# A change to a kernel

A Trainium2 kernel in Tile. Each change is traced through the code before it is run; then its result is given, and at the end why.

## The inputs

From the reference program:

~~~python
D_MODEL = 2048
BATCH = 1
SEQ = 256
DEPTH = 1
POOL_WIDTH = 1024
POOL_GROUPS = 4
POOL_WINDOWS = (2, 4, 8, 16)
POOL_GROUP_DIM = POOL_WIDTH // POOL_GROUPS
CONF_WIDTH = 1024
CONF_KERNEL = 31
SCONV_WIDTH = 1024
SCONV_KERNEL = 3
N_BRANCH = 3
OFF_POOL = POOL_WIDTH
OFF_CONF = OFF_POOL + 2 * CONF_WIDTH
OFF_SCONV = OFF_CONF + 3 * SCONV_WIDTH
D_IN = OFF_SCONV + N_BRANCH * D_MODEL
D_FF = 5504
FFN_KERNEL = 3
EPS = 1e-6
DEPTH_2 = 2
GRID_W = 64
CTX_LEN = 256
HD = 64
H_A = 8
D_A = H_A * HD
H_B = 12
HKV_B = 4
D_B = H_B * HD
KV_B = HKV_B * HD
H_C = 6
NOPE_C = 128
ROPE_DIM = 64
QK_C = NOPE_C + ROPE_DIM
V_C = 128
D_C = H_C * V_C
Q_LORA = 768
KV_LORA = 512
D_MIX = D_A + D_B + D_C
N_IN = 3 * D_A + D_B + 2 * KV_B + Q_LORA + KV_LORA + ROPE_DIM + D_MIX
NA_ROWS = 8
NA_COLS = 16
SW_WINDOW = 128
SW_BLOCK = 128
Q_BLOCK = 128
ROPE_BASE = 10000.0
ADA_SCALE = 0.5
NEG_INF = -1e30
_drawn_inputs = setup_inputs
def setup_inputs(seed=0):
    out = dict(first_inputs(seed))
    for name, value in second_inputs(seed + 1).items():
        if name != "x":
            out[name + "_2"] = value
    return out
def setup_inputs(seed=0):
    import zlib
    import numpy as np
    out = dict(_drawn_inputs(seed))
    spreads = {}
    factors = {'gate_b': 8.0,
     'pool_scale': 2.673,
     'conf_conv_b': 4.894,
     'conf_ln_g': 3.374,
     'conf_ln_b': 8.0,
     'ctx_2': 3.242,
     'norm_w_2': 8.0,
     'b_ada_2': 8.0,
     'qn_a_2': 8.0,
     'kn_a_2': 8.0,
     'rpb_a_2': 8.0,
     'qn_b_2': 8.0,
     'kn_b_2': 8.0,
     'sink_b_2': 8.0,
     'qa_norm_2': 8.0,
     'kva_norm_2': 8.0,
     'w_qb_2': 4.386,
     'qn_c_2': 8.0,
     'kn_c_2': 8.0}
    for name, (base, spread) in spreads.items():
        noise = np.random.default_rng([zlib.crc32(name.encode()), seed]).standard_normal(out[name].shape)
        drawn = base * np.exp(spread * noise) if base else spread * noise
        out[name] = __import__('jax').numpy.asarray(drawn.astype(out[name].dtype))
    for name, factor in factors.items():
        out[name] = (out[name] * factor).astype(out[name].dtype)
    return out
~~~

## The kernel

This version passes the check below. Parts that the changes do not touch are left out, as marked.

~~~python
import contextlib
import itertools
import numpy as np
import concourse.bass as bass
import concourse.tile as tile
from concourse import mybir
F32 = mybir.dt.float32
F32R = mybir.dt.float32r
BF16 = mybir.dt.bfloat16
I32 = mybir.dt.int32
AF = mybir.ActivationFunctionType
OP = mybir.AluOpType
AX = mybir.AxisListType
# ... lines 14 to 20 stand in the diff
NEG = -1e30
VEC1 = [("g1", 16), ("gate_b", 48), ("pool_scale", 8), ("cw", 31 * 8), ("cb", 8), ("lg", 8),
        ("lb", 8), ("sw", 24), ("g2", 16), ("fw", 3 * 86), ("fg", 16)]
VEC2 = [("nw", 16), ("bada", 48), ("qan", 6), ("kvan", 4), ("qna", 1), ("kna", 1), ("qnc", 1), ("knc", 1)]
ROW2 = [("qnb", 64), ("knb", 64), ("qnc", 64), ("knc", 64), ("sink", 12)]
GROUPS = ([(f"a{i}", (0, 1), [(c + 128 * i, 128) for c in (0, 1024, 512)] + [(4096, 64)] * (i == 3)) for i in range(4)]
          + [(f"b{g}", (0,), [(1536 + 192 * g, 192), (2560 + 64 * g, 64), (2304 + 64 * g, 64)]) for g in range(4)]
          + [(f"q{g}", (1,), [(1536 + 384 * g, 384)]) for g in range(2)]
          + [(f"kv{g}", (1,), [(2560 + 128 * g, 128), (2304 + 128 * g, 128)]) for g in range(2)])
def columns(layout):
    at, n = {}, 0
    for name, c in layout:
        at[name] = n
        n += c
    return at, n
def feat(a, n):
    a = np.asarray(a).reshape(-1, n, 128)
    return a.transpose(2, 0, 1).reshape(128, -1)
def ftiles(x):
    return np.ascontiguousarray(x.T.reshape(16, 128, T).transpose(1, 0, 2))
def wtiles(w):
    k, n = w.shape
    return np.ascontiguousarray(w.reshape(k // 128, 128, n // 128, 128).transpose(2, 1, 0, 3))
def wcols(w, cols):
# ... lines 45 to 48 left out
    return np.ascontiguousarray(w.reshape(k // nk, nk, 128, n).transpose(0, 2, 1, 3))
def lay_out(i):
# ... lines 51 to 55 left out
        feat(i["ffn_conv_w"][0], 86), feat(i["final_g"], 16)], axis=1)
    pos = np.arange(1, 17, dtype=np.float32)
    icnt = np.stack([1.0 / np.minimum(pos, float(w)) for w in (2, 4, 8, 16)]).astype(np.float32)
    o["icnt"] = np.broadcast_to(icnt.reshape(1, 64), (128, 64))
    o["ident"] = np.eye(128, dtype=np.float32)
    o["xT"] = ftiles(i["x"][0])
    o["w1in"] = wtiles(i["w_in"][0])
    pw = i["pool_w"][0].reshape(4, 2, 128, 2, 128).transpose(0, 3, 2, 1, 4)
    o["poolw"] = np.ascontiguousarray(pw).reshape(8, 128, 2, 128)
    o["proj"] = np.stack([wtiles(i[n][0]) for n in ("pool_proj", "conf_proj", "sconv_proj")], axis=1)
    o["wo"] = wtiles(i["w_o"][0])
    o["fup"] = wtiles(i["ffn_up"][0])
    o["fdn"] = wtiles(i["ffn_down"][0])
# ... lines 69 to 75 stand in the diff
            feat(i["norm_w_2"][l], 16), feat(i["b_ada_2"][l], 48), feat(i["qa_norm_2"][l], 6),
            feat(i["kva_norm_2"][l], 4), dup(i["qn_a_2"][l]), dup(i["kn_a_2"][l]),
            i["qn_c_2"][l][:128, None], i["kn_c_2"][l][:128, None]], axis=1)
    o["vec2"] = two(vec2)
    o["row2"] = two(lambda l: np.concatenate([
        i["qn_b_2"][l], i["kn_b_2"][l], i["qn_c_2"][l][128:], i["kn_c_2"][l][128:], i["sink_b_2"][l]]))
    for name, layers, cols in GROUPS:
        o["g_" + name] = np.stack([wcols(i["w_in_2"][l], cols) for l in layers])
    o["wcq"] = two(lambda l: wtiles(i["w_in_2"][l][:, 2816:4096]))
    o["wz"] = two(lambda l: wtiles(i["w_in_2"][l][:, 4160:]))
    o["wqb"] = two(lambda l: i["w_qb_2"][l].reshape(3, 2, 128, 3, 384).transpose(3, 0, 2, 1, 4))
    o["wkvb"] = two(lambda l: i["w_kvb_2"][l].reshape(4, 128, 6, 256).transpose(2, 1, 0, 3))
    o["wout"] = two(lambda l: wtiles(i["w_out_2"][l]))
# ... lines 89 to 94 left out
    o["rope"] = rope.reshape(2, 2, 128, 64).transpose(2, 0, 1, 3)
# ... lines 96 to 101 left out
    at = (kr - qr + 7) * 31 + np.clip(kc - qc, -15, 15) + 15
    at = np.where(ok, at, 15 * 31)
    flat = i["rpb_a_2"].reshape(2, 8, 15 * 31)
    flat = np.concatenate([flat, np.full((2, 8, 1), NEG, np.float32)], axis=2)
    o["bias"] = flat[:, :, at].reshape(2, 8, 2, 128, T).transpose(0, 1, 3, 2, 4)
    return {k: np.ascontiguousarray(v, dtype=np.float32) for k, v in o.items()}
class Split:
    def __init__(self, tiles, per):
        self.tiles, self.per = tiles, per
    def h(self, k):
        return self.tiles[k // self.per][:, k % self.per, 0]
    def l(self, k):
        return self.tiles[k // self.per][:, k % self.per, 1]
class Net:
    def __init__(self, tc, aps):
        self.tc, self.nc, self.a = tc, tc.nc, aps
# ... lines 118 to 125 stand in the diff
    def col(self, name, j=0, l=None):
        if l is None:
            c = self.at1[name] + j
            return self.vec1[:, c:c + 1]
        c = self.at2[name] + j
        return self.vec2[:, l, c:c + 1]
    def raw(self, ap):
        nk, nn = ap.shape[1], ap.shape[2]
        raw = self.wp.tile([128, 1024], F32, name="raw", tag="raw", bufs=3)[:, :nk * nn]
        self.nc.sync.dma_start(raw.rearrange("p (k c) -> p k c", c=nn), ap)
        return raw
    def w(self, ap, tok=False):
        nc = self.nc
        nk, nn = ap.shape[1], ap.shape[2]
        at = 32 if tok and nk * nn <= 992 else 0
        with self.tc.high_priority(offset=self.ahead):
            raw = self.loaded.pop(0) if self.loaded else self.raw(ap)
            wh = self.wp.tile([128, 1024], F32R, name="wh", tag="wh", bufs=3)[:, at:at + nk * nn]
            wl = self.wp.tile([128, 1024], F32R, name="wl", tag="wl", bufs=3)[:, at:at + nk * nn]
            nc.scalar.activation(wh, raw, AF.Copy)
            nc.vector.tensor_tensor(out=wl, in0=raw, in1=wh.bitcast(F32), op=OP.subtract)
        self.spend(nk * nn / 960 + 0.06)
        self.mark = wl[:, :1].bitcast(F32)
        return [(wh[:, k * nn:(k + 1) * nn], wl[:, k * nn:(k + 1) * nn]) for k in range(nk)]
    def spend(self, us):
        if self.counting:
# ... lines 152 to 158 stand in the diff
    def bank(self, tag="mm", bufs=None):
        if tag not in self.banks:
            tag = "at"
        return self.pp.tile([128, 512], F32, name=tag, tag=tag, bufs=bufs or self.banks[tag])
    def mm_chunk(self, ps, parts, first, last):
        mm = self.nc.tensor.matmul
        for i, (wh, wl, h, l) in enumerate(parts):
            mm(ps, wh, h, start=first and i == 0, stop=False)
            mm(ps, wh, l, start=False, stop=False)
        for i, (wh, wl, h, l) in enumerate(parts):
            mm(ps, wl, h, start=False, stop=last and i == len(parts) - 1)
    def mm_tok(self, ps, parts, first, last):
        mm = self.nc.tensor.matmul
        for i, (h, l, wh, wl) in enumerate(parts):
            mm(ps, h, wh, start=first and i == 0, stop=False)
            mm(ps, l, wh, start=False, stop=False)
        for i, (h, l, wh, wl) in enumerate(parts):
            mm(ps, h, wl, start=False, stop=last and i == len(parts) - 1)
    def feat_steps(self, ps, ap, xs, nk, start=0, end=None):
        for k0 in range(start, end or nk, 8):
# ... lines 179 to 181 left out
            self.earn((k1 - k0) * 0.32)
# ... lines 183 to 188 left out
    def job(self, name, steps, us):
        def f():
            self.results[name] = yield from steps
        self.jobs.append([name, f(), us])
    def step(self):
        while self.jobs:
# ... lines 195 to 198 left out
            self.jobs.pop(0)
        return None
    def result(self, name, keep=False):
        while any(j[0] == name for j in self.jobs):
            self.step()
        return self.results[name] if keep else self.results.pop(name)
    def weave(self, steps, own):
        for us in steps:
            total = sum(j[2] for j in self.jobs)
            self.fill(us * total / max(own, us))
            own -= us
    def fill(self, us):
        self.due += us
        while self.due > 0:
            got = self.step()
            if got is None:
                self.due = 0.0
                break
            self.due -= got
    def tmp(self, n=T, name="tmp", bufs=None):
# ... lines 219 to 224 stand in the diff
        v, y, a = (self.small(n, f"rs{c}") for c in "vya")
        if scale is None:
            v = ss
        else:
            nc.vector.tensor_scalar(v, ss, scale, eps, op0=OP.mult, op1=OP.add)
        nc.vector.tensor_scalar(y.bitcast(I32), v.bitcast(I32), 1, None, op0=OP.arith_shift_right)
        nc.vector.tensor_scalar(y.bitcast(I32), y.bitcast(I32), -1, 0x5f3759df, op0=OP.mult, op1=OP.add)
        nc.vector.tensor_scalar(v, v, -0.5, None, op0=OP.mult)
        for i in range(3):
            nc.vector.tensor_tensor(out=a, in0=y, in1=y, op=OP.mult)
            nc.vector.tensor_tensor(out=a, in0=a, in1=v, op=OP.mult)
            nc.vector.scalar_tensor_tensor(out if i == 2 else y, a, 1.5, y, op0=OP.add, op1=OP.mult)
    def token_sums(self, acc):
        n = acc.shape[1] // 128
        ps = self.bank("st")
# ... lines 240 to 243 left out
    def to_rows(self, cols, name="R"):
        nc, n = self.nc, cols.shape[1]
        ps = self.bank("st")
        for c in range(n):
            nc.tensor.matmul(ps[:, c * 128:(c + 1) * 128], cols[:, c:c + 1].to_broadcast([128, 128]),
                             self.ident, start=True, stop=True)
        R = self.st.tile([128, T], F32, name=name, tag="rows", bufs=2)[:, :n * 128]
# ... lines 251 to 258 left out
    def sumsq(self, acc, src, first, scale=1.0):
        nc = self.nc
        if first:
            nc.scalar.activation(acc, src, AF.Square, scale=scale)
        else:
            sq = self.tmp(name="sq")
            nc.scalar.activation(sq, src, AF.Square, scale=scale)
            nc.vector.tensor_tensor(out=acc, in0=acc, in1=sq, op=OP.add)
    def split2(self, h, l, src, scale=None, bias=None):
        nc = self.nc
        if bias is not None:
            nc.scalar.activation(h, src, AF.Identity, bias=bias)
            nc.vector.scalar_tensor_tensor(l, src, bias, h.bitcast(F32), op0=OP.add, op1=OP.subtract)
        elif scale is not None:
            nc.scalar.activation(h, src, AF.Identity, scale=scale)
            nc.vector.scalar_tensor_tensor(l, src, scale, h.bitcast(F32), op0=OP.mult, op1=OP.subtract)
        else:
            nc.scalar.activation(h, src, AF.Copy)
            nc.vector.tensor_tensor(out=l, in0=src, in1=h.bitcast(F32), op=OP.subtract)
    def split(self, xs, k, src, scale=None, bias=None):
        self.split2(xs.h(k), xs.l(k), src, scale, bias)
    def transpose(self, out, src):
        self.nc.tensor.transpose(out, src, self.ident)
    def later(self, n):
# ... lines 283 to 326 stand in the diff
        nc.gpsimd.dma_start(c, self.a["crow"].rearrange("v (k p) -> (v k) p", p=128))
        nc.scalar.activation(th, c, AF.Tanh, scale=0.5)
        nc.vector.scalar_tensor_tensor(th, th, 1.0, c, op0=OP.add, op1=OP.mult)
        nc.vector.tensor_scalar(th, th, 0.5, None, op0=OP.mult)
        nc.gpsimd.dma_start(self.silu.rearrange("v (k p) -> (v k) p", p=128), th)
    def block1(self):
        nc, a = self.nc, self.a
        col = self.col
        xt = [self.px.tile([128, 4, T], F32, name="x", tag="x", bufs=4) for _ in range(4)]
        x = [xt[k // 4][:, k % 4] for k in range(16)]
        with self.tc.high_priority(offset=3000):
            for q, (j, k) in enumerate(((8, 0), (8, 8), (16, 0), (None, None))):
                nc.sync.dma_start(xt[q], a["xT"][:, 4 * q:4 * q + 4])
                if j:
                    self.loaded.append(self.raw(a["w1in"][j][:, k:k + 8]))
            nc.scalar.dma_start(self.vec1, a["vec1"])
            nc.scalar.dma_start(self.ident, a["ident"])
        def slot(shape, dt=F32, name="slot"):
            t = self.big.tile([128, 4096], dt, name=name, tag="slot", bufs=5)
# ... lines 346 to 368 left out
                nc.scalar.activation(cacc[:, j], v[:, j], AF.Identity, bias=col("cb", j), scale=col("cw", 30 * 8 + j))
            for s in range(5 * n + 1, 5 * n + 6):
                nc.vector.scalar_tensor_tensor(cacc[:, j, s:], v[:, j, :T - s], col("cw", (30 - s) * 8 + j),
                                               cacc[:, j, s:], op0=OP.mult, op1=OP.add)
        for j in range(8):
            pv = proj_in(8 + j)
            pg = proj_in(16 + j)
            if j == 0:
                acc = self.tmp(name="acc")
                for k in range(16):
                    self.sumsq(acc, x[k], k == 0)
                R = self.rnorm_rows(acc, D, "R1")
                nc.gpsimd.tensor_copy(self.vec2[:, 0, :1], self.mark)
                nc.scalar.dma_start(self.vec2, a["vec2"].rearrange("l p c -> p l c"))
                self.silu_rows()
                self.rate = 0.88
            g = scaled(pg)
            nc.scalar.activation(g, g, AF.Sigmoid)
            t = scaled(pv)
            nc.vector.tensor_tensor(out=v[:, j], in0=t, in1=g, op=OP.mult)
            self.spend(1.0)
            self.urgent += [(1.5, lambda j=j, n=n: conv(j, n)) for n in range(6)]
        bra = bsplit("bra")
        def mixed(g, xp):
            for j in range(2):
                ps = self.bank()[:, :T]
                self.feat_out(ps, a["poolw"][2 * g + j], xp, 2)
                self.split(bra, 2 * g + j, ps, col("pool_scale", 2 * g + j))
            self.spend(0.8)
        xp = None
        pooled = self.big.tile([128, 4096], F32, name="pooled", tag="slot", bufs=5)
# ... lines 400 to 403 left out
        for g in range(4):
# ... lines 405 to 410 left out
            src, dst, step = u, s0, 1
            for _ in range(g + 1):
                nc.vector.tensor_tensor(out=dst[:, :, 8:], in0=src[:, :, 8:], in1=src[:, :, 8 - step:8 + T - step],
                                        op=OP.add)
                src, dst, step = dst, (s1 if dst is s0 else s0), step * 2
            w = 2 << g
            nc.vector.tensor_tensor(out=src[:, :, 8:7 + w], in0=src[:, :, 8:7 + w],
                                    in1=icnt[:, g, None, :w - 1].to_broadcast([128, 2, w - 1]), op=OP.mult)
            nc.vector.tensor_scalar(src[:, :, 7 + w:], src[:, :, 7 + w:], 1.0 / w, None, op0=OP.mult)
            nc.vector.tensor_tensor(out=src[:, :, 8:], in0=src[:, :, 8:], in1=u[:, :, 8:], op=OP.subtract)
            self.spend(2.5 + g)
            xp = Split([self.ht.tile([128, 3, 2, T], F32R, name="pooled", tag="ht")], 3)
            for j in range(2):
                self.split(xp, j, src[:, j, 8:])
# ... lines 425 to 443 left out
        for f in range(16):
# ... lines 445 to 450 left out
            if f == 2:
                while self.urgent:
                    self.urgent.pop(0)[1]()
# ... lines 454 to 491 left out
        hid = Split([slot([8, 2, T], F32R, "hid") for _ in range(5)]
                    + [self.ht.tile([128, 3, 2, T], F32R, name="hid5", tag="ht")], 8)
# ... lines 494 to 498 left out
        r = self.rnorm(acc, D)
        ready += [up(43), up(1)]
        R = self.to_rows(r, "R2")
        for j in range(43):
            ys = []
            for h in range(2):
                ps = ready.pop(0) if ready else up(43 * h + j)
# ... lines 506 to 508 left out
                ys.append(o)
            s = self.tmp()
            nc.scalar.activation(s, ys[0], AF.Silu)
            nc.vector.tensor_tensor(out=ys[1], in0=ys[1], in1=s, op=OP.mult)
            self.split(hid, j, ys[1])
            self.spend(2.8)
        xsc = xsplit("xsc")
        acc = self.st.tile([128, 2, T], F32, name="acc", tag="acc", bufs=1)
        for f in range(16):
            ps = self.bank()[:, :T]
            self.feat_out(ps, a["fdn"][f], hid, 43)
            nc.vector.tensor_tensor(out=x[f], in0=x[f], in1=ps, op=OP.add)
            self.sumsq(acc[:, 0], x[f], f == 0)
            self.sumsq(acc[:, 1], x[f], f == 0, col("fg", f))
# ... lines 523 to 528 stand in the diff
            if f in (8, 10):
                next(ctx)
                self.spend(6)
            if f == 11:
                self.run(ctx)
                self.spend(10)
        return xt, acc, xsc
    def norm_conv(self, v, c):
        nc = self.nc
        half = (slice(0, 4), slice(4, 8))
        wide = lambda row: row[:, None, :].to_broadcast([128, 4, T])
        def total(x):
            out = self.tmp()
# ... lines 542 to 548 left out
        mps = self.bank("st")
        nc.tensor.matmul(mps[:, :T], self.ones.to_broadcast([128, 128]), lsum, start=True, stop=True)
        mean = self.tmp()
        nc.scalar.mul(mean, mps[:, :T], 1.0 / 1024)
        for h in half:
            nc.vector.tensor_tensor(out=c[:, h], in0=c[:, h], in1=wide(mean), op=OP.subtract)
# ... lines 555 to 561 left out
        for h in half:
            nc.vector.tensor_tensor(out=c[:, h], in0=c[:, h], in1=wide(RL), op=OP.mult)
# ... lines 564 to 570 left out
    def mod_ready(self, l):
        nc = self.nc
        g = self.cr.tile([128, 2, 16], F32, name="gain", tag=f"gain{l}", bufs=1)
        nw = self.vec2[:, l, self.at2["nw"]:self.at2["nw"] + 16]
        for v in range(2):
            nc.vector.scalar_tensor_tensor(g[:, v], self.mod[l][:, v, 16:32], 1.0, nw, op0=OP.add, op1=OP.mult)
        self.gain[l] = g
    def modulate(self, xs, k, src, gain, R, shift):
        t = self.tmp(name="h")
        self.nc.vector.scalar_tensor_tensor(t, src, gain, R, op0=OP.mult, op1=OP.mult)
        self.split(xs, k, t, bias=shift)
    def ctx_in(self, xsc):
        nc, l = self.nc, 0
# ... lines 584 to 603 stand in the diff
        s, r = self.small(4, "s34"), self.small(4, "r34")
        r3, r4 = r[:, :2], r[:, 2:]
        nc.vector.tensor_scalar(s, self.token_sums(acc.rearrange("p s t -> p (s t)")), 1.0 / D, None, op0=OP.mult)
        nc.vector.tensor_scalar(s[:, :2], s[:, :2], EPS, None, op0=OP.add)
        nc.vector.scalar_tensor_tensor(s[:, 2:], s[:, :2], EPS, s[:, 2:], op0=OP.mult, op1=OP.add)
        self.rsqrt(r, s)
        R = self.to_rows(r4, "R4")
        g = self.small(16, "g34")
        nc.vector.tensor_tensor(out=g, in0=self.gain[l][:, 0], in1=self.vec1[:, self.at1["fg"]:self.at1["fg"] + 16],
                                op=OP.mult)
        nc.vector.tensor_copy(self.r3, r3)
        nc.vector.tensor_copy(self.fg, self.vec1[:, self.at1["fg"]:self.at1["fg"] + 16])
        for k in range(0, 16, 4):
            nc.gpsimd.dma_start(self.xo[:, k:k + 4], x[k // 4])
        self.xl = self.lat_split()
        for k in range(16):
            yield
            self.modulate(self.xl, k, x[k // 4][:, k % 4], g[:, k:k + 1], R, self.mod[l][:, 0, k:k + 1])
    def ctx_split(self):
        return Split([self.p1.tile([128, 8, 2, T], F32R, name="xc", tag="xs", bufs=2) for _ in range(2)], 8)
    def lat_split(self):
        return Split([self.xlp.tile([128, 2, 2, T], F32R, name="xl", tag="xl", bufs=8) for _ in range(8)], 2)
    def group(self, l, name, toks, handler, ctx_from=0):
# ... lines 627 to 630 left out
        for c in range(nch):
            w = self.w(ap[c], tok=True)
            for t in toks:
                xs = self.xl if t < 2 else self.xc
# ... lines 635 to 641 left out
                if t % 2:
                    us = nk * 6 * (n - c0) / 2400
                    self.earn(us)
                    yield us
    def rope_tables(self, row, scale, name):
        nc = self.nc
        w = self.sm.tile([128, 64], F32, name="rw", tag="rw", bufs=2)
        nc.vector.tensor_scalar(w, row, scale, None, op0=OP.mult)
        cosw = self.sm.tile([128, 4, 64], F32, name="cosw", tag="cosw", bufs=2)
        sinw = self.sm.tile([128, 2, 64], F32, name="sinw", tag="sinw", bufs=2)
        nc.vector.tensor_tensor(out=cosw[:, :2], in0=self.rope[:, 0], in1=w[:, None, :].to_broadcast([128, 2, 64]),
                                op=OP.mult)
        nc.vector.tensor_copy(cosw[:, 2:], w[:, None, :].to_broadcast([128, 2, 64]))
# ... lines 655 to 661 left out
    def rotate(self, x, tab):
# ... lines 663 to 666 left out
        nt, nh = x.shape[1], x.shape[2]
# ... lines 668 to 671 left out
        r = self.sm.tile([128, 2, 3, 64], F32, name="rot", tag="rot", bufs=1)[:, :, :nh]
        parts = lambda a: a.rearrange("p n (a b c) -> p n a b c", b=2, c=16)
        for t in range(2):
            sv = sinw[:, t].rearrange("p (a b c) -> p a b c", b=2, c=16)
            for b in range(2):
                nc.vector.tensor_tensor(out=parts(r[:, t])[:, :, :, b], in0=parts(x[:, t])[:, :, :, 1 - b],
                                        in1=sv[:, None, :, b].to_broadcast([128, nh, 2, 16]), op=OP.mult)
        nc.vector.tensor_tensor(out=x, in0=x, in1=cosw[:, :nt, None, :].to_broadcast([128, nt, nh, 64]), op=OP.mult)
        nc.vector.tensor_tensor(out=x[:, :2], in0=x[:, :2], in1=r, op=OP.add)
    def head_sums(self, ss, src, n, d):
        nc = self.nc
        sq = self.tmp(512, "sq")[:, :n * d].rearrange("p (n d) -> p n d", d=d)
        nc.scalar.activation(sq, src, AF.Square)
# ... lines 685 to 699 left out
    def stack_query(self, q, scale=None, qs=None):
# ... lines 701 to 704 left out
        nc.vector.tensor_copy(dup[:, :nq], q[:, :, None, :].to_broadcast([128, nq, 2, 64]))
# ... lines 706 to 711 left out
    def attend(self, l, scores, v, dv, out, bias=None, band=False, sink=None, early=False):
# ... lines 713 to 715 left out
        def prob():
            return self.sm.tile([128, 512], F32, name="p", tag="p", bufs=3)
# ... lines 718 to 733 left out
        def weights_ctx():
# ... lines 735 to 738 left out
            if sink is not None:
                nc.vector.tensor_tensor(out=nmax[:, 2:], in0=nmax[:, 2:], in1=sink[1].to_broadcast([128, 2]), op=OP.min)
# ... lines 741 to 744 left out
        def turned(p):
# ... lines 746 to 748 left out
            pt = self.sm.tile([128, 512], F32, name="pt", tag="pt", bufs=2)
# ... lines 750 to 796 left out
        nc.vector.tensor_tensor(out=out, in0=o, in1=rec[:, :nq, None].to_broadcast([128, nq, dv]), op=OP.mult)
# ... lines 798 to 800 left out
    def scores2(self, qs, kt):
        def f(ps, qt, lo, hi, last):
            mm = self.nc.tensor.matmul
            for i in range(2):
                mm(ps, qs[:, i, qt * 128:(qt + 1) * 128], kt[:, lo:hi], start=i == 0, stop=last and i == 1)
        return f
    def proj(self, l, kind, i, nh, nk):
        nc = self.nc
        nq = 2 if l else 4
        last = kind == "a" and i == 3
        n = nh + 2 * nk + last
# ... lines 812 to 814 left out
        ss = self.st.tile([128, 4, 7], F32, name="ssab", tag="ssab", bufs=2)[:, :, :n]
# ... lines 816 to 819 left out
        if last:
            kpe = self.sm.tile([128, 4, 64], F32, name="kpe", tag="kpe", bufs=1)
        if l and nk and nh:
            nc.gpsimd.memset(ss[:, 2:, :nh], 1.0)
        def keep(t, ps):
# ... lines 825 to 830 left out
            if last:
# ... lines 832 to 836 left out
        nt = len(toks)
        t, u = (self.small(nt * n, x) for x in ("rsq", "rsp"))
        view = lambda a: a.rearrange("p (a b) -> p a b", b=n)
        nc.vector.tensor_copy(view(t), ss[:, :nt])
        if last:
            sspe = self.st.tile([128, 4], F32, name="sspe", tag="sspe", bufs=1)
# ... lines 843 to 848 left out
        for x, c in ((k, nh + nk), (q, 0)):
# ... lines 850 to 852 left out
            nc.vector.tensor_tensor(out=x, in0=x, in1=r[:, :x.shape[1], c:c + m, None].to_broadcast(list(x.shape)),
# ... lines 854 to 857 left out
    def heads_ab(self, l):
# ... lines 859 to 864 left out
        def load(unit):
            kind, i, h = unit
            if h or (kind, i) in group:
                return
            ot = self.ab.tile([128, 4, 192], F32, name="oab", tag="ot", bufs=2)
            if kind == "b" and l:
                if i % 2 == 0:
                    for name in ("kv", "q"):
                        group[name] = self.result(f"{name}{i // 2}")
                    stack[unit] = group["kv"][3]
                kv, kt = group["kv"][0], group["kv"][2]
                q = group["q"][1][:, :, i % 2 * 3:i % 2 * 3 + 3]
                group[kind, i] = kv[:, :, i % 2 * 64:i % 2 * 64 + 64], q, kt[:, i % 2], ot
            else:
                v, q, kt, stack[unit] = self.result(f"{kind}{i}")
                group[kind, i] = v, q, (kt if kind == "a" else kt[:, 0]), ot
        def query(unit):
            kind, i, h = unit
            q = group[kind, i][1]
            if unit in stack:
                yield from stack.pop(unit)
# ... lines 886 to 892 left out
        load(units[0])
        self.rate = RATES[l][0]
        def head(unit):
# ... lines 896 to 898 left out
            qs, bias = ready.pop(unit)
# ... lines 900 to 912 left out
        ahead = 0
        for n, unit in enumerate(units):
            for us in itertools.islice(run, lead - ahead):
                yield us
            for u in units[n + 1:n + 3]:
                load(u)
# ... lines 919 to 925 left out
            at = 6 if nq == 4 else 3
            ahead = 0
            for i, us in enumerate(run):
                yield us
                while ahead < lead and ahead < lead - (at - 1 - i):
                    yield next(following)
                    ahead += 1
            run = following
    def proj_c(self, l):
        nc = self.nc
        nq = 2 if l else 4
        r = self.st.tile([128, 2, 4], F32, name="rc", tag="rcc", bufs=1)
        r2 = self.st.tile([128, 2, 4], F32, name="r2", tag="r2c", bufs=1)
        parts = {}
        kpe, sspe = self.kpe
        def norm(i, acc, n):
            nt = acc.shape[1] // 128
            self.rsqrt(r[:, i, :nt], self.token_sums(acc), 1.0 / n)
            nc.vector.tensor_tensor(out=r2[:, i, :nt], in0=r[:, i, :nt], in1=r[:, i, :nt], op=OP.mult)
        for name, j0, n, vec, nt in (("ckv", 6, 4, "kvan", 4), ("cq", 0, 6, "qan", nq)):
            acc = self.tmp(512, "acc")
            tiles = []
            for j in range(n):
                ps = self.bank()
                for k0 in (0, 8):
                    w = self.w(self.a["wcq"][l, j0 + j][:, k0:k0 + 8])
                    for i, (wh, wl) in enumerate(w):
                        k = k0 + i
                        for m, (wp, pt) in enumerate(((wh, "h"), (wh, "l"), (wl, "h"))):
                            for s in range(nt // 2):
                                xs = self.xc if s else self.xl
                                x = xs.h(k) if pt == "h" else xs.l(k)
# ... lines 958 to 964 stand in the diff
                if j == 0:
                    nc.scalar.activation(acc[:, :nn], ps[:, :nn], AF.Square)
                else:
                    sq = self.tmp(512, "sq")
                    nc.scalar.activation(sq[:, :nn], ps[:, :nn], AF.Square)
                    nc.vector.tensor_tensor(out=acc[:, :nn], in0=acc[:, :nn], in1=sq[:, :nn], op=OP.add)
                tiles.append(t)
            parts[name] = tiles
            if name == "ckv":
                norm(1, acc, 512)
                self.rotate(kpe, self.rope_tables(self.row("knc", 64), 1.0, "kc"))
        return parts["cq"], parts["ckv"], r, r2, kpe, sspe, lambda: norm(0, acc[:, :nn], 768)
    def heads_c(self, l, pc):
# ... lines 978 to 984 left out
        qs, ks, vs, parts = {}, {}, {}, {}
        def products(banks, src, w, k0, first, last, nt, done):
            n = 0
            for t in range(nt):
                sl = slice(t * 128, (t + 1) * 128)
                self.mm_tok(banks[t], [(src[k][:, 0, sl], src[k][:, 1, sl], wh, wl) for k, (wh, wl) in enumerate(w, k0)],
                            first, last)
                if last:
                    done(t)
                n = w[0][0].shape[1]
            self.earn(len(w) * 3 * nt * n / 2400)
        def project_kv(h):
            parts[h] = self.p1.tile([128, 4, 2, 512], F32R, name="work", tag="xs", bufs=2)
# ... lines 998 to 1010 left out
        def norm_q(g):
            qh = qs[g].rearrange("p t (h d) -> p t h d", d=192)
            ss, rs = self.small(2 * nq, "ssq"), self.small(2 * nq, "rsq")
# ... lines 1014 to 1016 left out
            wide = lambda a: a[:, 0, :nq, None].to_broadcast([128, nq, 2])
            nc.vector.tensor_tensor(out=view(ss), in0=view(ss), in1=wide(r2), op=OP.mult)
            self.rsqrt(rs, ss, 1.0 / 192)
            nc.vector.tensor_tensor(out=view(rs), in0=view(rs), in1=wide(r), op=OP.mult)
            nc.vector.tensor_tensor(out=qh, in0=qh, in1=view(rs)[:, :, :, None].to_broadcast([128, nq, 2, 192]), op=OP.mult)
            self.rotate(qh[:, :, :, 128:], tab)
        def norm_k(h):
# ... lines 1024 to 1030 left out
            nc.vector.tensor_tensor(out=kn, in0=kn, in1=rt[:, :, None].to_broadcast([128, 4, 128]), op=OP.mult)
            hl = parts[h][:, 2, 0].rearrange("p (t s d) -> p t s d", s=2, d=64)
            kp = self.tmp(256, "kp").rearrange("p (t d) -> p t d", d=64)
            nc.vector.tensor_tensor(out=kp, in0=kpe, in1=rs[:, :, None].to_broadcast([128, 4, 64]), op=OP.mult)
            self.split2(hl[:, :, 0], hl[:, :, 1], kp)
        def turn(h):
            work = parts[h]
# ... lines 1038 to 1056 left out
        def scores(work):
            kn, qn, qr, kr = work[:, 0], work[:, 1], work[:, 2], work[:, 3, 0]
            def f(ps, qt, lo, hi, last):
# ... lines 1060 to 1065 left out
                mm(ps, qr[:, 1, c], kr[:, lo:hi], start=False, stop=last)
# ... lines 1067 to 1078 left out
        for h in range(6):
            v = vs[h]
            if h == 4:
                self.ys = Split([self.ab.tile([128, 2, 2, T], F32R, name="ys", tag="cq", bufs=6) for _ in range(6)]
                                + [self.xlp.tile([128, 2, 2, T], F32R, name="ys", tag="xl", bufs=8) for _ in range(2)], 2)
# ... lines 1084 to 1088 left out
            for i, _ in enumerate(self.attend(l, scores(parts[h]), lambda t: v[:, t], 128, ot, early=True)):
# ... lines 1090 to 1108 left out
    def mix(self, merge):
        gates = self.jobs.pop(0)[1] if self.jobs else iter(())
# ... lines 1111 to 1119 left out
    def gates(self, l, s, fs):
        nc = self.nc
        for f in fs:
            ps = self.bank()[:, :T]
            yield from self.feat_steps(ps, self.a["wz"][l, f], self.xc if s else self.xl, 16)
            th = self.sm.tile([128, T], F32, name="z", tag="z", bufs=2)
# ... lines 1126 to 1130 left out
    def merge(self, l, s, ys, chunks):
        nc = self.nc
        def load(c):
            if s:
                y, z = (self.sm.tile([128, 512], F32, name="ym", tag=x, bufs=n) for x, n in (("p", 3), ("pt", 2)))
            else:
                yz = self.px.tile([128, 2, 512], F32, name="yz", tag="ckv", bufs=4)
                y, z = yz[:, 0], yz[:, 1]
            y, z = (a.rearrange("p (t c) -> p t c", t=2) for a in (y, z))
            nc.gpsimd.dma_start(z, self.zd[l][:, s, 2 * c:2 * c + 2])
            n = 128 if s == 0 and c == 7 else T
            nc.gpsimd.dma_start(y[:, :, :n], self.od[l][s * T:s * T + T, c * T:c * T + n].rearrange("(t p) c -> p t c", p=128))
            return y, z
        loaded = load(chunks[0])
        yield 0.0
        for c, following in zip(chunks, list(chunks[1:]) + [None]):
            y, z = loaded
            if following is not None:
                loaded = load(following)
            for j in range(2):
                tp = self.bank("tp")
                for t in range(2):
                    src = self.kept[:, t] if s == 0 and 2 * c + j == 15 else y[:, t, j * 128:(j + 1) * 128]
                    self.transpose(tp[:, t * 128:(t + 1) * 128], src)
# ... lines 1155 to 1158 left out
    def out_proj(self, l, s, ys, resid, handler, between=None):
        first = []
        if between is not None:
            for f in range(3):
                first.append((f, self.bank()[:, :T]))
# ... lines 1164 to 1166 left out
        for f in range(16):
            ps = first[f][1] if first[f:] else self.bank()[:, :T]
            yield from self.feat_steps(ps, self.a["wout"][l, f], ys, 16, 8 if first[f:] else 0)
            handler(f, ps, self.mod[l][:, s, 32 + f:33 + f], resid(f))
# ... lines 1171 to 1173 left out
    def layer(self, l):
        src = self.a["row2"]
        self.rows2 = self.sm.tile([128, 268], F32, name="rows2", tag="rows2", bufs=1)
        self.nc.sync.dma_start(self.rows2, bass.AP(tensor=src.tensor, offset=src.offset + l * 268, ap=[[0, 128], [1, 268]]))
        self.nsink = self.small(12, "nsink")
        self.nc.vector.tensor_scalar(self.nsink, self.row("sink", 12), -1.0, None, op0=OP.mult)
        self.rate, self.turns = 0.0, 2
        with self.phase("ab"):
# ... lines 1182 to 1184 left out
            if l:
                self.job("q0", self.proj(l, "q", 0, 6, 0), 15.4)
                while self.jobs:
# ... lines 1188 to 1197 left out
            fs = range(PRE[l], 8 if l else 16)
            self.job("z", self.gates(l, 1 - l, fs), 5.13 * len(fs))
            self.weave(self.heads_ab(l), 68 if l else 105)
            while self.jobs:
                self.step()
        self.turns, self.rate = 1, RATES[l][1]
        with self.phase("c"):
            pc = self.proj_c(l)
            fs = [14, 15, *range(8 if l else 0, 14)]
            self.job("zl", self.gates(l, 0, fs), 5.1 * len(fs))
            self.heads_c(l, pc)
            while self.jobs:
                self.step()
            self.later(len(self.tasks) - (0 if l else self.left))
            self.rate = RATES[l][2]
            last = self.merge(l, 0, self.ys, [7])
            next(last)
            if l == 0:
                self.out_layer0(last)
            else:
                self.run(self.out_proj(1, 0, self.ys, self.resid(self.x1), self.done, last))
    @contextlib.contextmanager
    def phase(self, name):
        pool = lambda n, **k: self.tc.tile_pool(name=n, bufs=1, reuse_waits="tile", **k)
        with pool("l" + name, side="left") as self.px, pool("r" + name, side="right") as self.ab:
            yield
    def block2(self):
        nc = self.nc
        self.counting, self.credit = False, 0.0
        self.plan = ((9, 4, 4, 0.6, 5), (6, 3, 3, 0, 4))
        tasks, gates = self.modulation_tasks(1)
        self.tasks += tasks
        self.left = len(tasks)
        self.layer(0)
        self.tasks += gates
# ... lines 1233 to 1237 left out
    def out_layer0(self, last):
        nc = self.nc
        sums = self.st.tile([128, 2, T], F32, name="acc", tag="acc", bufs=1)
        ysc, streams = self.ctx_split(), []
        for s, src in ((0, self.xo), (1, self.a["ctxT"])):
# ... lines 1243 to 1255 left out
            steps = self.out_proj(0, s, ysc if s else self.ys, self.resid(src), done, None if s else last)
            self.weave(steps, 82)
            if s == 0:
                self.result("merge")
                self.later(len(self.tasks))
                self.mod_ready(1)
            R = self.rnorm_rows(sq, D, f"Rn{s}")
            xs = self.ctx_split() if s else self.lat_split()
            for k in range(16):
                self.modulate(xs, k, xn[k // 4][:, k % 4], self.gain[1][:, s, k:k + 1], R, self.mod[1][:, s, k:k + 1])
            streams.append(xs)
            if s == 0:
                for i in range(4):
                    nc.gpsimd.dma_start(self.x1[:, 4 * i:4 * i + 4], xn[i])
        self.xl, self.xc = streams
    def resid(self, src):
        piece = {}
        def f(k):
            if k % 2 == 0:
                piece[0] = self.tmp(512, "xr").rearrange("p (k t) -> p k t", t=T)
                self.nc.sync.dma_start(piece[0], src[:, k:k + 2])
# ... lines 1277 to 1283 stand in the diff
    n = Net(tc, aps)
    n.mod, n.gain = {}, {}
    def pool(es, name, **k):
        return es.enter_context(tc.tile_pool(name=name, bufs=1, **k))
    with contextlib.ExitStack() as es:
        right = dict(side="right", reuse_waits="tile")
        n.cp, n.wp, n.st, n.cr, n.p1 = (pool(es, x, side="left") for x in ("cp", "wp", "st", "cr", "p1"))
        dr = pool(es, "dr", space=DRAM)
        n.r3, n.fg = (n.cr.tile([128, c], F32, name=x) for x, c in (("r3", 2), ("fg", 16)))
        n.xo, n.x1 = (dr.tile([128, 16, T], F32, name=x) for x in ("xo", "x1"))
        n.od = [dr.tile([512, D], F32, name=f"od{l}") for l in range(2)]
        n.zd = [dr.tile([128, 2, 16, T], F32, name=f"zd{l}") for l in range(2)]
        n.cr.tile([128, 16], F32, name="pad", tag="pad")
        n.at1, n1 = columns(VEC1)
        n.at2, n2 = columns(VEC2)
        n.atr, _ = columns(ROW2)
        n.vec2 = n.cp.tile([128, 2, n2], F32, name="vec2")
        n.ident = n.cp.tile([128, 128], F32, name="ident")
        n.ones = n.cp.tile([128, 1], F32, name="ones")
        nc.gpsimd.memset(n.ones, 1.0)
        n.silu = dr.tile([2, D], F32, name="silu")
        ex = contextlib.ExitStack()
# ... lines 1306 to 1321 stand in the diff
        lat = n.lat_in(x, acc)
        for i, _ in enumerate(n.gates(0, 1, range(PRE[0]))):
            for _ in range(2 if i else 0):
                next(lat, None)
        for _ in lat:
            pass
        ex.close()
        n.sm.tile([128, 48], F32, name="pad", tag="pad")
        n.rope = n.sm.tile([128, 2, 2, 64], F32, name="rope", bufs=1)
        nc.sync.dma_start(n.rope, aps["rope"])
        n.identr = n.sm.tile([128, 128], F32R, name="identr", bufs=1)
        nc.vector.tensor_copy(n.identr, n.ident)
        n.band = n.sm.tile([128, 2, 128], F32R, name="band", bufs=1)
# ... lines 1335 to 1338 left out
def kernel(**inputs):
# ... lines 1340 to 1349 left out
    return np.ascontiguousarray(y.transpose(2, 1, 0).reshape(1, T, D))
~~~

## The check

Each version is built for the chip and then run in the instruction-level simulator with its race detector on. The run must end, and the outputs must be finite and agree with the reference within bounds. A version can fail by a data race, a semaphore race, a deadlock, NaN or inf, wrong values, a read of memory that it has not written, or a refusal by the build. The simulator fills memory that was never written with NaN and refuses most reads of bytes that still belong to an earlier tile. Tile gives a tile its slot at its first write; tiles of one tag take their slots in the order in which the code first writes them, while other ready work may be reordered; a deadlock over slots is found when the kernel is built.

## Change 1, to the kernel above

~~~diff
--- before.py
+++ after.py
@@ -14,7 +14,7 @@
 PSUM = bass.MemoryType.PSUM
 DRAM = bass.MemoryType.DRAM
 PRE = (6, 2)
-RATES = ((0.53, 0.45, 0.4), (0.3, 0.3, 0.5))
+RATES = ((0.3, 0.25, 0.25), (0.2, 0.2, 0.3))
 T = 256
 D = 2048
 EPS = 1e-6
@@ -69,7 +69,7 @@
     o["ctxT"] = ftiles(i["ctx_2"][0])
     o["crow"] = np.stack([i["c_2"][0], i["c_ctx_2"]])
     two = lambda f: np.stack([f(l) for l in range(2)])
-    o["wada"] = two(lambda l: i["w_ada_2"][l].reshape(4, 512, 24, 2, 128).transpose(2, 0, 4, 3, 1))
+    o["wada"] = two(lambda l: i["w_ada_2"][l].reshape(2, 1024, 48, 128).transpose(0, 2, 3, 1))
     def vec2(l):
         dup = lambda a: np.concatenate([a, a]).reshape(128, 1)
         return np.concatenate([
@@ -118,8 +118,8 @@
         self.tasks, self.urgent = [], []
         self.credit, self.rate = 0.0, 0.0
         self.ahead = 400
-        self.floor, self.deep = 0, 5
         self.loaded = []
+        self.raws, self.follow = [], True
         self.jobs, self.results = [], {}
         self.counting = True
         self.due = 0.0
@@ -152,7 +152,7 @@
             self.credit -= us
     def earn(self, us):
         self.credit = min(self.credit + us * self.rate, 4.0)
-        while self.credit > 0 and (self.urgent or len(self.tasks) > self.floor):
+        while self.credit > 0 and (self.urgent or self.tasks):
             cost, f = (self.urgent or self.tasks).pop(0)
             f()
             self.credit -= cost
@@ -219,6 +219,8 @@
         tag = f"tmp{n}"
         return self.sm.tile([128, n], F32, name=name, tag=tag, bufs=bufs or self.tmps[tag])
     def small(self, n, name, bufs=2):
+        if name in ("rsv", "rsy", "rsa", "rsq", "rsp"):
+            return self.st.tile([128, 28], F32, name=name, tag=name, bufs=3)[:, :n]
         return self.st.tile([128, n], F32, name=name, tag=f"s_{name}{n}", bufs=bufs)
     def rsqrt(self, out, ss, scale=None, eps=EPS):
         nc, n = self.nc, out.shape[1]
@@ -283,44 +285,50 @@
         for _ in range(min(n, len(self.tasks))):
             self.tasks.pop(0)[1]()
     def mod_tile(self, name):
-        return self.mp.tile([128, 512], F32, name=name, tag="rawm", bufs=self.deep)
-    def modulation(self, l, parts, last):
+        return self.wp.tile([128, 1024], F32, name=name, tag="rawm", bufs=2)
+    def modulation(self, l, last):
         nc = self.nc
         mod = self.cr.tile([128, 2, 48], F32, name="mod", tag=f"mod{l}", bufs=1)
-        crow, raws = [None], []
+        crow = [None]
         def rows(q):
-            c = self.cr.tile([128, 2, 512], F32, name="crow", tag="crow", bufs=1)
+            c = self.cr.tile([128, 2, 1024], F32, name="crow", tag="crow", bufs=1)
             src = self.silu
-            nc.gpsimd.dma_start(c, bass.AP(tensor=src.tensor, offset=src.offset + q * 512,
-                                         ap=[[0, 128], [D, 2], [1, 512]]))
+            nc.gpsimd.dma_start(c, bass.AP(tensor=src.tensor, offset=src.offset + q * 1024,
+                                         ap=[[0, 128], [D, 2], [1, 1024]]))
             crow[0] = c
         def load(q, f, wait=False):
             raw = self.mod_tile("rawm")
             if wait:
                 nc.gpsimd.tensor_copy(raw[:, :1], self.mark)
-            nc.gpsimd.dma_start(raw, self.a["wada"][l, f // 2, q, :, f % 2])
-            raws.append(raw)
+            nc.gpsimd.dma_start(raw, self.a["wada"][l, q, f])
+            self.raws.append(raw)
         def dots(q, f, follow):
-            raw = raws.pop(0)
+            if not self.raws:
+                load(q, f)
+            raw = self.raws.pop(0)
             for v in range(1 if last and f >= 32 else 2):
-                junk = self.cr.tile([128, 512], BF16, name="junk", tag="junk", bufs=1)
+                junk = self.cr.tile([128, 1], BF16, name="junk", tag="junk", bufs=1).to_broadcast([128, 1024])
                 m = mod[:, v, f:f + 1]
                 nc.vector.tensor_tensor_reduce(
                     out=junk, in0=raw, in1=crow[0][:, v], op0=OP.mult, op1=OP.add,
                     scale=1.0, scalar=self.col("bada", f, l) if q == 0 else m, accum_out=m)
-            if follow:
+            if follow and self.follow:
                 load(*follow)
         lists = []
         for fs in ((0, 32), (32, 48)):
-            order = [(q, f) for q in range(4) for f in range(*fs)]
-            ahead = 4
-            tasks = [(0.0, lambda at=at: load(*at, wait=True)) for at in order[:ahead]]
-            for (q, f), follow in zip(order, order[ahead:] + [None] * ahead):
+            order = [(q, f) for q in range(2) for f in range(*fs)]
+            tasks = [(0.0, lambda at=order[0]: load(*at, wait=True))]
+            for (q, f), follow in zip(order, order[1:] + [None]):
                 if f == fs[0]:
-                    tasks += [(0.0, lambda q=q: rows(q)), (7.0, lambda: None)]
-                tasks.append((0.7 if last and f >= 32 else 1.35, lambda q=q, f=f, follow=follow: dots(q, f, follow)))
+                    tasks += [(0.0, lambda q=q: rows(q)), (6.0, lambda: None)]
+                tasks.append((1.25 if last and f >= 32 else 2.5, lambda q=q, f=f, follow=follow: dots(q, f, follow)))
             lists.append(tasks)
         return mod, lists
+    def drain(self):
+        self.follow = False
+        while self.raws:
+            self.tasks.pop(0)[1]()
+        self.follow = True
     def silu_rows(self):
         nc = self.nc
         c, th = (self.tmp(name=x)[:32, :128] for x in ("c", "cth"))
@@ -523,6 +531,7 @@
             self.spend(1.2)
             if f == 8:
                 self.later(len(self.tasks) - self.left)
+                self.drain()
                 self.rate = 0.0
                 self.mod_ready(0)
                 ctx = self.ctx_in(xsc)
@@ -584,20 +593,20 @@
         acc = self.tmp(name="acc")
         def piece(q):
             t = self.mod_tile("xc").rearrange("p (k t) -> p k t", t=T)
-            nc.sync.dma_start(t, self.a["ctxT"][:, 2 * q:2 * q + 2])
+            nc.sync.dma_start(t, self.a["ctxT"][:, 4 * q:4 * q + 4])
             return t
-        for q in range(8):
+        for q in range(4):
             t = piece(q)
-            for k in range(2):
+            for k in range(4):
                 self.sumsq(acc, t[:, k], q == 0 and k == 0)
         yield
         r = self.rnorm(acc, D)
         yield
         R = self.to_rows(r, "Rc")
-        for q in range(8):
+        for q in range(4):
             t = piece(q)
-            for k in range(2):
-                f = 2 * q + k
+            for k in range(4):
+                f = 4 * q + k
                 self.modulate(xsc, f, t[:, k], self.gain[l][:, 1, f:f + 1], R, self.mod[l][:, 1, f:f + 1])
     def lat_in(self, x, acc):
         nc, l = self.nc, 0
@@ -958,7 +967,8 @@
                                 first = k == 0 and m == 0
                                 nc.tensor.matmul(ps[:, s * T:(s + 1) * T], wp, x, start=first and s == 0,
                                                  stop=k == 15 and m == 2, skip_group_check=True)
-                    self.earn(1.28 * nt)
+                    if j < n - 1:
+                        self.earn(1.28 * nt)
                 t = (self.px if name == "ckv" else self.ab).tile([128, 2, 512], F32R, name=name, tag=name, bufs=n)
                 nn = nt * 128
                 self.split2(t[:, 0, :nn], t[:, 1, :nn], ps[:, :nn], self.col(vec, j, l))
@@ -1277,7 +1287,7 @@
             return piece[0][:, k % 2]
         return f
     def modulation_tasks(self, l):
-        self.mod[l], lists = self.modulation(l, None, l == 1)
+        self.mod[l], lists = self.modulation(l, l == 1)
         return lists
 def net_kernel(tc, aps, stage=2):
     nc = tc.nc
@@ -1306,16 +1316,15 @@
         n.px = pool(ex, "px", side="left")
         n.vec1 = n.px.tile([128, n1], F32, name="vec1")
         with contextlib.ExitStack() as e2:
-            n.big, n.sm, n.ht, n.mp = (pool(e2, x, side="right") for x in ("big", "sm1", "ht", "mp1"))
+            n.big, n.sm, n.ht = (pool(e2, x, side="right") for x in ("big", "sm1", "ht"))
             n.pp = pool(e2, "pp1", space=PSUM)
             n.banks = {"mm": 7, "st": 1}
             n.tmps = {"tmp256": 7}
             n.tasks, deferred = n.modulation_tasks(0)
-            n.left = n.floor = len(deferred)
+            n.left = len(deferred)
             n.tasks += deferred
             x, acc, n.xc = n.block1()
-        n.floor, n.deep = 0, 4
-        n.xlp, n.sm, n.mp = (pool(es, x, **right) for x in ("xl", "sm2", "mp2"))
+        n.xlp, n.sm = (pool(es, x, **right) for x in ("xl", "sm2"))
         n.pp = pool(es, "pp2", space=PSUM, reuse_waits="tile")
         n.banks = {"mm": 4, "at": 3, "o": 1}
         n.tmps = {"tmp256": 2, "tmp512": 2}
~~~

### Trace

1. The hunks in order.
   - `RATES` is lowered.
   - `wada` becomes [layer, q(2), f(48), 128, 1024].
   - `floor`/`deep` go; `raws` moves onto the object, and a flag `self.follow` is added.
   - `earn` loses its floor.
   - `small` pools five names into one 28-wide tile per name, 3 slots.
   - `mod_tile` moves to `wp`, tag `rawm`, 2 slots of 4 KiB.
   - `modulation` works on 1024-long rows, with `junk` a broadcast [128,1], load-ahead 1, and a new `drain`.
   - Block 1 calls `drain` at f == 8.
   - `ctx_in` uses four pieces of 4 chunks.
   - `proj_c` skips `earn` for the last j.
   - Pools `mp1`/`mp2` go.

2. Weight layout. `reshape(2, 1024, 48, 128).transpose(0, 2, 3, 1)` puts element [q, f, p, r] at input row q·1024+r and output column f·128+p. The load `self.a["wada"][l, q, f]` is [128,1024], equal to the tile. `rows(q)` starts at `q * 1024`, takes 1024 values and steps `D` = 2048 between the two vectors, so crow[:, v, r] is vector v at q·1024+r. Row halves match. Each half is added once: q = 0 starts from `bada`, q = 1 from `m`. Indices close.

3. Do the FIFO entries stay paired with their (q, f)? First list: the load task gives raws = [(0,0)]. `rows(0)`, a delay, then dots(0,0) pops it and loads (0,1). A middle trip, dots(0,31), loads (1,0). Then `rows(1)` runs, and dots(1,0) pops its own tile. The last, dots(1,31), has follow None and leaves raws empty. The second list begins with its own load (0,32). Since `raws` is shared by both layers, an overlap would mispair, but tasks are appended in sequence and each list ends empty. Pairing holds.

4. Can two `rawm` slots deadlock? dots(0,0) reads slot A; the follow load writes B. dots(0,1) reads B; its follow load needs A, released by dots(0,0), already earlier on VectorE. At the half change, load (1,0) needs the slot of (0,30), then `rows(1)` needs the only `crow` slot, released by dots(0,31). That instruction needs the older crow and raw, both issued earlier on the gpsimd queue. Every wait points backwards.

5. With the floor gone, may the deferred list start inside block 1 and hold a slot that `ctx_in` needs? Yes, it may start: `earn` now runs all tasks. At f == 8, `self.later(len(self.tasks) - self.left)` then has a zero or negative count; `range(min(n, ...))` is empty. Next comes `self.drain()`. With one raw pending, it pops tasks until dots consumes it; `self.follow = False` prevents a new load. If the pending load came before `rows`, the pops run rows, the delay and then dots. raws is empty afterwards and `follow` is True again. The next dots finds nothing and does `load(q, f)` itself with its own q, f, then loads its follow. The pairing survives the break.

6. Could tasks take `rawm` tiles between the context pieces after that? `self.rate = 0.0` follows `drain`; a credit that `earn` left at or below zero with tasks pending cannot rise. `ctx_in` thus runs alone on the tag. Its pieces: q = 0 loads chunks 0..3, q = 3 chunks 12..15, as 4·256 = 1024 columns. Each piece is read before the next but one needs its slot. `f = 4 * q + k` covers 0..15 in both passes. If the first list is unfinished, `later` runs exactly its remainder, so columns 0..31 exist for `mod_ready(0)`.

7. First writers. `vec2` and the silu rows are written at j == 0 before `self.rate = 0.88`; the order of calls keeps the tasks after them. `load(wait=True)` reads `self.mark`, the newest `wl`, still live. Self-loads read no mark. The GpSimd write of one column, then the DMA over it, is a tracked write-after-write dependency on one tile.

8. The operand `junk`: [128,1] bf16 broadcast to 1024, a step-0 write by VectorE. The Trainium skill describes writes counted against the destination pattern: 1024 elements are produced and 1024 are promised. It warns of repeated destinations for a DMA; this is an engine write whose value is never read. The useful result goes through `accum_out`, and the ALU is fp32. `self.ones.to_broadcast` shows the method exists on a tile. A two-byte element at an aligned address is legal. No failure follows from the lines.

9. `small` at 28 wide: is any request wider? `proj` asks nt·n with `ss` declared [128, 4, 7], so at most 28; `norm_q` asks 2·nq ≤ 8; `lat_in` 2. `norm_conv`'s request, if any, is left out. Can three shared slots lock? `rsv/rsy/rsa` are used up inside one `rsqrt` call. `rsq`/`rsp` in `proj` belong to the phase "ab" jobs, run head first one at a time; `norm_q` uses its own at once in phase "c". A fourth live tile does not arise. With `scale` None, the `rsv` tile is never written, so takes no slot.

10. `proj_c`: skipping `earn` on the last j only delays tasks. Before `out_layer0` the call `later(len(self.tasks) - self.left)` finishes layer 0's deferred gates; `self.later(len(self.tasks))` precedes `mod_ready(1)`; layer 1's `later` clears the rest. Lower rates therefore cannot leave a modulation column unwritten.

11. Space. Per partition, block 1: `rawm` +8 KiB, `crow` +4 KiB, `mp1` −10 KiB, `junk` about −1 KiB: near +1 KiB. Afterwards `mp2` gave 8 KiB, so near +3 KiB. The five shared tags take 5·3·112 = 1680 bytes unpadded and replace many per-width tags. The whole total cannot be formed from the printed lines.

12. Weighing: no certain fault stands. The riskiest new access is the `rawm` slot shared by `ctx_in` and modulation, closed by `drain` and the zero rate. Remaining doubts are the step-0 output and the unformed space total. The forecast is a pass.

Verdict before the run: it passes the check (chance of passing: 80 in 100).

### Result

The version was refused by the build.

~~~text
AssertionError: ISA TENSOR_TENSOR_REDUCE output 0 (junk_4688): the access pattern [[1, 128], [0, 1024]] ([step, count] pairs, steps in elements) names some elements more than once. No semaphore wait can go between two writes of one instruction, and bass does not define which of them stays (an accumulating DMA loses additions). Name each element once, or split the instruction into several, each waiting for the one before to complete.
  line 182, in feat_steps: self.earn((k1 - k0) * 0.32)
  line 157, in earn: f()
  line 324, in <lambda>: tasks.append((1.25 if last and f >= 32 else 2.5, lambda q=q, f=f, follow=follow: dots(q, f, follow)))
  line 312, in dots: nc.vector.tensor_tensor_reduce(
~~~

## Trying a fix

The message refuses output 0 of `tensor_tensor_reduce`, `junk_4688`: `[[1, 128], [0, 1024]]` is 128 partitions one element apart, then 1024 writes at step 0, all to one element per partition. Change 1 set this off: `junk` became a [128, 1] BF16 tile with `.to_broadcast([128, 1024])`. Step 8 took the matching write count as enough, but each element must also be named once. Broadcasts elsewhere in the printed code are inputs, which may repeat. A repair needs distinct scratch elements; the product cannot go into `raw`, which the second `v` still reads. A dense 1024-wide `junk` takes 2048 bytes. Two reductions over halves share the former 1024 bytes, with `m` carrying the first sum into the second. That keeps the 1024-long loads and the two-slot `rawm`.

~~~diff
--- before.py
+++ after.py
@@ -308,9 +308,10 @@
             raw = self.raws.pop(0)
             for v in range(1 if last and f >= 32 else 2):
-                junk = self.cr.tile([128, 1], BF16, name="junk", tag="junk", bufs=1).to_broadcast([128, 1024])
                 m = mod[:, v, f:f + 1]
-                nc.vector.tensor_tensor_reduce(
-                    out=junk, in0=raw, in1=crow[0][:, v], op0=OP.mult, op1=OP.add,
-                    scale=1.0, scalar=self.col("bada", f, l) if q == 0 else m, accum_out=m)
+                for s in (0, 512):
+                    junk = self.cr.tile([128, 512], BF16, name="junk", tag="junk", bufs=1)
+                    nc.vector.tensor_tensor_reduce(
+                        out=junk, in0=raw[:, s:s + 512], in1=crow[0][:, v, s:s + 512], op0=OP.mult, op1=OP.add,
+                        scale=1.0, scalar=self.col("bada", f, l) if q == 0 and s == 0 else m, accum_out=m)
             if follow and self.follow:
                 load(*follow)
~~~

Each output now has 512 elements at step 1, so no element repeats. The bias enters only at q == 0 and s == 0; the other three partial sums start from `m`, as the four quarters did before change 1. The single `junk` slot turns over in order on VectorE. Scratch grows from 2 to 1024 bytes per partition, on top of 8 KiB for `rawm` and 4 KiB more for `crow`, against 10 or 8 KiB freed. The unformed space total is the main risk. Chance of passing: 70 in 100.

The patched version was refused by the build.

~~~text
ValueError: Not enough space for pool "rab" with 38 kb per partition, max_allocated=0 in MemoryType.SB. There was 37.4375 kb per partition left
  Pool allocated at kernel.py:1233
  line 1357, in kernel: net_kernel(tc, aps)
  line 1299, in net_kernel: with contextlib.ExitStack() as es:
~~~

### A second try, on top of the first

The first fault is gone: the repeated-element refusal no longer appears. What shows now is a space fault that it hid and the first patch deepened. Pool "rab", opened by `phase("ab")`, wants 38 kb per partition and 37.4375 kb is left, so 0.5625 kb, or 576 bytes, is missing. The first patch made `junk` 1024 bytes in place of a two-byte element (likely 32 bytes padded); `cr` stays open under both phases, so those bytes come off the space for "rab". Pieces of 256 elements return 512 bytes, 64 too few. Pieces of 128 take 256 bytes and return 768, which leaves 38.1875 kb. Narrowing the scratch is preferred to fewer slots for `small` or `rawm`, which could bring a deadlock, or to smaller loads, which would undo the change.

~~~diff
--- before.py
+++ after.py
@@ -309,8 +309,8 @@
             for v in range(1 if last and f >= 32 else 2):
                 m = mod[:, v, f:f + 1]
-                for s in (0, 512):
-                    junk = self.cr.tile([128, 512], BF16, name="junk", tag="junk", bufs=1)
+                for s in range(0, 1024, 128):
+                    junk = self.cr.tile([128, 128], BF16, name="junk", tag="junk", bufs=1)
                     nc.vector.tensor_tensor_reduce(
-                        out=junk, in0=raw[:, s:s + 512], in1=crow[0][:, v, s:s + 512], op0=OP.mult, op1=OP.add,
+                        out=junk, in0=raw[:, s:s + 128], in1=crow[0][:, v, s:s + 128], op0=OP.mult, op1=OP.add,
                         scale=1.0, scalar=self.col("bada", f, l) if q == 0 and s == 0 else m, accum_out=m)
             if follow and self.follow:
~~~

Pool "rab" gains 768 bytes and fits with 192 to spare. Eight dense pieces cover 0 to 1023 once, the bias enters only in the first, and `m` carries the sum through the rest in VectorE order. The instruction count of the sums rises fourfold. Whether the pools of phase "c" fit cannot be counted from the printed lines, and a later fault of the change may still be hidden; these two are the main risks. Chance of passing: 66 in 100.

The patched version passed the check.

The run confirms that the 128-element pieces build, fit and agree with the reference; the patched version was not run on a chip. It cures the fault and keeps the 1024-long loads, but gives up the single 1024-long reduction for eight short ones. "a space fault that it hid" is wrong on the try's own numbers: at the likely 32 bytes, 38.40625 kb would have been left, so the first patch brought that shortage.

## Why change 1 failed

The rule comes from the first message: an instruction's output may name each element once. That nothing reads `junk` does not matter, because the check looks at the access pattern and not at its use. Before the change the full `[128, 512]` tile gave each product its own element.

The second run adds a rule of space: a pool must fit in what the pools still open leave of each partition, when it is opened. Scratch in `cr` stays allocated under both phases, so each byte that makes `junk` distinct comes off theirs. The first patch gave `junk` its former 1024 bytes back and did not fit, so the larger `crow` needed space that the change had saved there. A repair has to meet both rules. The second try does so with distinct elements in a short tile that one piece after another reuses, since Tile orders the writes of separate instructions.

On a chip. The build refuses this version, so no program exists and nothing reaches a chip.

The trace in hindsight. Step 8 went wrong. It saw "a step-0 write by VectorE" and closed it because 1024 elements are produced and 1024 are promised. An exact count does not make the elements distinct. It recalled the Trainium skill's warning on DMA destinations that name an element more than once, then set it aside as a DMA matter without a line that allows it for an engine output.

Its precedent, `self.ones.to_broadcast([128, 128])`, is a matmul input; `out=junk` is the broadcast that is written. Step 12 kept the step-0 output as a remaining doubt but still forecast a pass.

Step 11 rightly left the total open: it counted `junk` as about 1 KiB saved, and the second run showed that giving those bytes back was too much for "rab".

Step 9 also gives `lat_in` a width of 2; `self.small(4, "r34")` passed to `self.rsqrt(r, s)` makes it 4, still within 28. The patched version keeps the shared `rawm` slots, `raws` and `drain` of steps 3 to 6, and the check passed with them.

To carry over. When a change shrinks a scratch output by giving it a broadcast view, check whether the step-0 pattern is on a written operand: the builder refuses an output that names an element more than once, even if nothing reads it. Then count whether the space that distinct elements take still fits.
